# Expert phase with a gathered-row path: dot products of fetched expert rows on the Vector engine, their output buffer, and the ring of row buffers around them

A Trainium2 kernel in raw Bass, reviewed for correctness before it was run.

## The reference

~~~python
import math
import jax, jax.numpy as jnp
from jax import lax
import numpy as np
D_MODEL = 1024
BATCH = 1
SEQ = 1024
DEPTH = 1
DEC_BATCH = 8
DEC_SEQ = 8
PAST_LEN = 1024
PAGE_SIZE = 128
DIL_GROUPS = ((128, 1), (512, 4), (2048, 16))
N_GROUPS = 3
N_SLOTS = 8
HEAD_DIM = 64
ATT_W = N_GROUPS * N_SLOTS * HEAD_DIM
ATT_OUT = N_SLOTS * HEAD_DIM
ROPE_THETA = 10000.0
BAND_BLOCK = 128
D_CONV = D_MODEL
CONV_WIDTH = 3
PEER_HEADS = 8
PEER_N_KEYS = 128
PEER_N_EXPERTS = PEER_N_KEYS * PEER_N_KEYS
PEER_D_KEY = 256
PEER_TOPK = 16
PEER_CHUNK = 128
LN_EPS = 1e-5
DEEPNORM_ALPHA = (2.0 * DEPTH) ** 0.25
DEEPNORM_BETA = (8.0 * DEPTH) ** -0.25
N_IN = 3 * ATT_W + 3 * D_CONV + 2 * D_MODEL
NEG_INF = -1e30
kernel_name = "dilated_conv_peer_hybrid_step"
def layer_norm(x, g, b):
    xf = x.astype(jnp.float32)
    mu = jnp.mean(xf, axis=-1, keepdims=True)
    var = jnp.mean(jnp.square(xf - mu), axis=-1, keepdims=True)
    y = (xf - mu) * lax.rsqrt(var + LN_EPS) * g.astype(jnp.float32) + b.astype(jnp.float32)
    return y.astype(x.dtype)
def rope(x, pos):
    half = HEAD_DIM // 2
    inv_freq = ROPE_THETA ** (-jnp.arange(half, dtype=jnp.float32) / half)
    ang = pos.astype(jnp.float32)[:, None] * inv_freq[None, :]
    cos = jnp.cos(ang)[:, None, None, :]
    sin = jnp.sin(ang)[:, None, None, :]
    xf = x.astype(jnp.float32)
    x1, x2 = xf[..., :half], xf[..., half:]
    return jnp.concatenate([x1 * cos - x2 * sin, x2 * cos + x1 * sin], axis=-1).astype(x.dtype)
def mixer_projections(x, pos, w_in):
    n, s, _ = x.shape
    z = jnp.einsum('nsd,de->nse', x, w_in)
    bounds = [ATT_W, 2 * ATT_W, 3 * ATT_W, 3 * ATT_W + D_CONV, 3 * ATT_W + 2 * D_CONV,
              3 * ATT_W + 3 * D_CONV, 3 * ATT_W + 3 * D_CONV + D_MODEL]
    q, k, v, c_in, c_b, c_c, g_a, g_c = jnp.split(z, bounds, axis=-1)
    q = rope(q.reshape(n, s, N_GROUPS, N_SLOTS, HEAD_DIM), pos)
    k = rope(k.reshape(n, s, N_GROUPS, N_SLOTS, HEAD_DIM), pos)
    v = v.reshape(n, s, N_GROUPS, N_SLOTS, HEAD_DIM)
    u = c_c * c_in
    return q, k, v, u, c_b, g_a, g_c
def dilated_band_attention(q, k, v, dil, span):
    n, s, h, c = q.shape
    m = s // dil
    nb = -(-m // BAND_BLOCK)
    mp = nb * BAND_BLOCK
    def to_blocks(a):
        a = a.reshape(n, m, dil, h, c).transpose(0, 2, 1, 3, 4)
        a = jnp.pad(a, ((0, 0), (0, 0), (0, mp - m), (0, 0), (0, 0)))
        return a.reshape(n, dil, nb, BAND_BLOCK, h, c).astype(jnp.float32)
    qb, kb, vb = to_blocks(q), to_blocks(k), to_blocks(v)
    def with_prev(a):
        prev = jnp.pad(a, ((0, 0), (0, 0), (1, 0), (0, 0), (0, 0), (0, 0)))[:, :, :nb]
        return jnp.concatenate([prev, a], axis=3)
    kk, vv = with_prev(kb), with_prev(vb)
    scores = jnp.einsum('brnqhc,brnkhc->brnhqk', qb, kk) * (c ** -0.5)
    qi = jnp.arange(BAND_BLOCK)[:, None]
    ki = jnp.arange(2 * BAND_BLOCK)[None, :]
    dist = BAND_BLOCK + qi - ki
    in_band = (dist >= 0) & (dist <= span)
    has_prev = (jnp.arange(nb) > 0)[:, None, None] | (ki >= BAND_BLOCK)[None]
    mask = in_band[None] & has_prev
    scores = jnp.where(mask[:, None], scores, NEG_INF)
    mx = jnp.max(scores, axis=-1, keepdims=True)
    p = jnp.exp(scores - mx)
    den = jnp.sum(p, axis=-1, keepdims=True)
    out = jnp.einsum('brnhqk,brnkhc->brnqhc', p / den, vv)
    lse = (mx + jnp.log(den))[..., 0]
    out = out.reshape(n, dil, mp, h, c)[:, :, :m].transpose(0, 2, 1, 3, 4).reshape(n, s, h, c)
    lse = lse.transpose(0, 1, 2, 4, 3).reshape(n, dil, mp, h)[:, :, :m].transpose(0, 2, 1, 3).reshape(n, s, h)
    return out, lse
def dilated_cached_attention(q, k_all, v_all, n_prev, dil, span):
    t = q.shape[1]
    c = q.shape[-1]
    idx = n_prev + jnp.arange(t)[:, None] - dil * jnp.arange(span + 1)[None, :]
    valid = idx >= 0
    idx = jnp.maximum(idx, 0)
    kg = jnp.take(k_all, idx, axis=1).astype(jnp.float32)
    vg = jnp.take(v_all, idx, axis=1).astype(jnp.float32)
    scores = jnp.einsum('nthc,ntjhc->nthj', q.astype(jnp.float32), kg) * (c ** -0.5)
    scores = jnp.where(valid[None, :, None, :], scores, NEG_INF)
    mx = jnp.max(scores, axis=-1, keepdims=True)
    p = jnp.exp(scores - mx)
    den = jnp.sum(p, axis=-1, keepdims=True)
    out = jnp.einsum('nthj,ntjhc->nthc', p / den, vg)
    lse = (mx + jnp.log(den))[..., 0]
    return out, lse
def combine_groups(outs, lses, dtype):
    w = jax.nn.softmax(jnp.stack(lses, axis=0), axis=0)
    o = jnp.einsum('gnsh,gnshc->nshc', w, jnp.stack(outs, axis=0))
    n, s = o.shape[0], o.shape[1]
    return o.reshape(n, s, ATT_OUT).astype(dtype)
def short_conv(u_ext, conv_w):
    t = u_ext.shape[1] - (CONV_WIDTH - 1)
    z = u_ext[:, 0:t] * conv_w[0]
    for j in range(1, CONV_WIDTH):
        z = z + u_ext[:, j:j + t] * conv_w[j]
    return z
def peer_ffn(h, peer_w_q, peer_keys_1, peer_keys_2, peer_u, peer_v):
    n, s, d = h.shape
    tok = h.reshape(n * s, d)
    n_tok = n * s
    n_pad = -(-n_tok // PEER_CHUNK) * PEER_CHUNK
    tok = jnp.pad(tok, ((0, n_pad - n_tok), (0, 0)))
    half = PEER_D_KEY // 2
    k1 = peer_keys_1.astype(jnp.float32)
    k2 = peer_keys_2.astype(jnp.float32)
    def block(xc):
        qy = jnp.einsum('cd,de->ce', xc, peer_w_q).astype(jnp.float32)
        qy = qy.reshape(xc.shape[0], PEER_HEADS, PEER_D_KEY)
        s1 = jnp.einsum('chk,nk->chn', qy[..., :half], k1)
        s2 = jnp.einsum('chk,nk->chn', qy[..., half:], k2)
        v1, i1 = lax.top_k(s1, PEER_TOPK)
        v2, i2 = lax.top_k(s2, PEER_TOPK)
        cand = (v1[..., :, None] + v2[..., None, :]).reshape(xc.shape[0], PEER_HEADS, PEER_TOPK * PEER_TOPK)
        cid = (i1[..., :, None] * PEER_N_KEYS + i2[..., None, :]).reshape(xc.shape[0], PEER_HEADS, PEER_TOPK * PEER_TOPK)
        sc, pos = lax.top_k(cand, PEER_TOPK)
        eid = jnp.take_along_axis(cid, pos, axis=-1)
        g = jax.nn.softmax(sc, axis=-1)
        u = jnp.take(peer_u, eid, axis=0)
        act = jax.nn.gelu(jnp.einsum('cd,chkd->chk', xc, u).astype(jnp.float32), approximate=False)
        vv = jnp.take(peer_v, eid, axis=0)
        return jnp.einsum('chk,chkd->cd', (g * act).astype(xc.dtype), vv)
    out = lax.map(block, tok.reshape(n_pad // PEER_CHUNK, PEER_CHUNK, d))
    return out.reshape(n_pad, d)[:n_tok].reshape(n, s, d)
def finish_layer(x, y_att, z_conv, c_b, g_a, g_c, w_branch_attn, w_branch_conv, w_out,
                 ln1_g, ln1_b, peer_w_q, peer_keys_1, peer_keys_2, peer_u, peer_v, ln2_g, ln2_b):
    br_a = jnp.einsum('nse,ed->nsd', y_att, w_branch_attn)
    br_c = jnp.einsum('nse,ed->nsd', c_b * z_conv, w_branch_conv)
    merged = jax.nn.sigmoid(g_a) * br_a + jax.nn.sigmoid(g_c) * br_c
    mix = jnp.einsum('nsd,de->nse', merged, w_out)
    h = layer_norm(DEEPNORM_ALPHA * x + mix, ln1_g, ln1_b)
    f = peer_ffn(h, peer_w_q, peer_keys_1, peer_keys_2, peer_u, peer_v)
    return layer_norm(DEEPNORM_ALPHA * h + f, ln2_g, ln2_b)
def setup_inputs(seed: int = 0) -> dict:
    key = jax.random.key(seed)
    ks = jax.random.split(key, 24)
    def nrm(k, shape, scale):
        return jax.random.normal(k, shape, jnp.float32) * scale
    x_prompt = nrm(ks[0], (BATCH, SEQ, D_MODEL), 1.0)
    x_sample = nrm(ks[1], (DEC_BATCH, DEC_SEQ, D_MODEL), 1.0)
    cache_kv_w128 = nrm(ks[2], (DEPTH, DEC_BATCH, min(128, PAST_LEN), 2, N_SLOTS, HEAD_DIM), 1.0)
    cache_kv_w512 = nrm(ks[3], (DEPTH, DEC_BATCH, min(512, PAST_LEN), 2, N_SLOTS, HEAD_DIM), 1.0)
    cache_kv_w2048 = nrm(ks[4], (DEPTH, DEC_BATCH, min(2048, PAST_LEN), 2, N_SLOTS, HEAD_DIM), 1.0)
    state_conv = nrm(ks[5], (DEPTH, DEC_BATCH, CONV_WIDTH - 1, D_CONV), 1.0)
    w_qk = nrm(ks[6], (DEPTH, D_MODEL, 2 * ATT_W), D_MODEL ** -0.5)
    w_v = nrm(ks[7], (DEPTH, D_MODEL, ATT_W), D_MODEL ** -0.5 * DEEPNORM_BETA)
    w_rest = nrm(ks[8], (DEPTH, D_MODEL, 3 * D_CONV + 2 * D_MODEL), D_MODEL ** -0.5)
    w_in = jnp.concatenate([w_qk, w_v, w_rest], axis=-1)
    conv_w = nrm(ks[9], (DEPTH, CONV_WIDTH, D_CONV), CONV_WIDTH ** -0.5)
    w_branch_attn = nrm(ks[10], (DEPTH, ATT_OUT, D_MODEL), ATT_OUT ** -0.5)
    w_branch_conv = nrm(ks[11], (DEPTH, D_CONV, D_MODEL), D_CONV ** -0.5)
    w_out = nrm(ks[12], (DEPTH, D_MODEL, D_MODEL), D_MODEL ** -0.5 * DEEPNORM_BETA)
    ln1_g = 1.0 + nrm(ks[13], (DEPTH, D_MODEL), 0.05)
    ln1_b = nrm(ks[14], (DEPTH, D_MODEL), 0.02)
    peer_w_q = nrm(ks[15], (DEPTH, D_MODEL, PEER_HEADS * PEER_D_KEY), D_MODEL ** -0.5)
    peer_keys_1 = nrm(ks[16], (DEPTH, PEER_N_KEYS, PEER_D_KEY // 2), (PEER_D_KEY // 2) ** -0.5)
    peer_keys_2 = nrm(ks[17], (DEPTH, PEER_N_KEYS, PEER_D_KEY // 2), (PEER_D_KEY // 2) ** -0.5)
    peer_u = nrm(ks[18], (DEPTH, PEER_N_EXPERTS, D_MODEL), D_MODEL ** -0.5)
    peer_v = nrm(ks[19], (DEPTH, PEER_N_EXPERTS, D_MODEL), DEEPNORM_BETA)
    ln2_g = 1.0 + nrm(ks[20], (DEPTH, D_MODEL), 0.05)
    ln2_b = nrm(ks[21], (DEPTH, D_MODEL), 0.02)
    return {"x_prompt": x_prompt, "x_sample": x_sample,
            "cache_kv_w128": cache_kv_w128, "cache_kv_w512": cache_kv_w512,
            "cache_kv_w2048": cache_kv_w2048, "state_conv": state_conv,
            "w_in": w_in, "conv_w": conv_w, "w_branch_attn": w_branch_attn,
            "w_branch_conv": w_branch_conv, "w_out": w_out, "ln1_g": ln1_g, "ln1_b": ln1_b,
            "peer_w_q": peer_w_q, "peer_keys_1": peer_keys_1, "peer_keys_2": peer_keys_2,
            "peer_u": peer_u, "peer_v": peer_v, "ln2_g": ln2_g, "ln2_b": ln2_b}
def reference(x_prompt, x_sample, cache_kv_w128, cache_kv_w512, cache_kv_w2048, state_conv,
              w_in, conv_w, w_branch_attn, w_branch_conv, w_out, ln1_g, ln1_b,
              peer_w_q, peer_keys_1, peer_keys_2, peer_u, peer_v, ln2_g, ln2_b):
    caches = (cache_kv_w128, cache_kv_w512, cache_kv_w2048)
    seq = x_prompt.shape[1]
    dec_seq = x_sample.shape[1]
    pos_p = jnp.arange(seq)
    pos_s = PAST_LEN + jnp.arange(dec_seq)
    xp, xs = x_prompt, x_sample
    kv_p = [[], [], []]
    kv_s = [[], [], []]
    conv_p = []
    conv_s = []
    for layer in range(DEPTH):
        tail = (w_branch_attn[layer], w_branch_conv[layer], w_out[layer], ln1_g[layer], ln1_b[layer],
                peer_w_q[layer], peer_keys_1[layer], peer_keys_2[layer], peer_u[layer], peer_v[layer],
                ln2_g[layer], ln2_b[layer])
        q, k, v, u, c_b, g_a, g_c = mixer_projections(xp, pos_p, w_in[layer])
        outs, lses = [], []
        for gi, (win, dil) in enumerate(DIL_GROUPS):
            o, lse = dilated_band_attention(q[:, :, gi], k[:, :, gi], v[:, :, gi], dil, win // dil)
            outs.append(o)
            lses.append(lse)
            keep = min(win, seq)
            kv_p[gi].append(jnp.stack([k[:, seq - keep:, gi], v[:, seq - keep:, gi]], axis=2))
        y_att = combine_groups(outs, lses, xp.dtype)
        u_ext = jnp.pad(u, ((0, 0), (CONV_WIDTH - 1, 0), (0, 0)))
        z_conv = short_conv(u_ext, conv_w[layer])
        conv_p.append(u_ext[:, u_ext.shape[1] - (CONV_WIDTH - 1):])
        xp_next = finish_layer(xp, y_att, z_conv, c_b, g_a, g_c, *tail)
        q, k, v, u, c_b, g_a, g_c = mixer_projections(xs, pos_s, w_in[layer])
        outs, lses = [], []
        for gi, (win, dil) in enumerate(DIL_GROUPS):
            buf = caches[gi][layer]
            n_prev = buf.shape[1]
            k_all = jnp.concatenate([buf[:, :, 0], k[:, :, gi]], axis=1)
            v_all = jnp.concatenate([buf[:, :, 1], v[:, :, gi]], axis=1)
            o, lse = dilated_cached_attention(q[:, :, gi], k_all, v_all, n_prev, dil, win // dil)
            outs.append(o)
            lses.append(lse)
            n_all = k_all.shape[1]
            kv_s[gi].append(jnp.stack([k_all[:, n_all - n_prev:], v_all[:, n_all - n_prev:]], axis=2))
        y_att = combine_groups(outs, lses, xs.dtype)
        u_ext = jnp.concatenate([state_conv[layer].astype(u.dtype), u], axis=1)
        z_conv = short_conv(u_ext, conv_w[layer])
        conv_s.append(u_ext[:, u_ext.shape[1] - (CONV_WIDTH - 1):])
        xs_next = finish_layer(xs, y_att, z_conv, c_b, g_a, g_c, *tail)
        xp, xs = xp_next, xs_next
    return (xp, xs,
            jnp.stack(kv_p[0]), jnp.stack(kv_p[1]), jnp.stack(kv_p[2]), jnp.stack(conv_p),
            jnp.stack(kv_s[0]), jnp.stack(kv_s[1]), jnp.stack(kv_s[2]), jnp.stack(conv_s))
_drawn_inputs = setup_inputs
def setup_inputs(seed=0):
    import zlib
    import numpy as np
    out = dict(_drawn_inputs(seed))
    spreads = {}
    factors = {'ln2_b': 2.755}
    for name, (base, spread) in spreads.items():
        noise = np.random.default_rng([zlib.crc32(name.encode()), seed]).standard_normal(out[name].shape)
        drawn = base * np.exp(spread * noise) if base else spread * noise
        out[name] = __import__('jax').numpy.asarray(drawn.astype(out[name].dtype))
    for name, factor in factors.items():
        out[name] = (out[name] * factor).astype(out[name].dtype)
    return out
~~~

## The kernel before

This version failed with a data race:

~~~text
RaceCondition: Single-core race (core 0)
WRITE(junk) without proper synchronization with prior op WRITE(junk) which is DVE instruction #2945, but this WRITE is only synchronized with DVE instructions through #2943.
Prior Instruction I-16978 : DVE TENSOR_TENSOR_REDUCE wait:S[urow_in0]>=16 out=[dt.float32@junk_set:[[1024, 128], [1, 1024]], dt.float32@dots_set:[[16, 128], [1, 1]]] in=[dt.float32@u_row_set:[[6144, 128], [1, 1024]], dt.float32@h_row_set:[[2048, 128], [1, 1024]], 0, 1] isa_opcode=174 verify=True op_name=TENSOR_TENSOR_REDUCE rd1_en=True subdim=0 shape=CustomDveShape.TTSS imm2=0.0 row=2 perf_max=0 stateful=False 
Current Instruction I-16980 : DVE TENSOR_TENSOR_REDUCE wait:S[urow_in1]>=16 out=[dt.float32@junk_set:[[1024, 128], [1, 1024]], dt.float32@dots_set+1:[[16, 128], [1, 1]]] in=[dt.float32@u_row_set+1024:[[6144, 128], [1, 1024]], dt.float32@h_row_set:[[2048, 128], [1, 1024]], 0, 1] isa_opcode=174 verify=True op_name=TENSOR_TENSOR_REDUCE rd1_en=True subdim=0 shape=CustomDveShape.TTSS imm2=0.0 row=2 perf_max=0 stateful=False 
~~~

Parts that the change does not touch are left out, as marked.

~~~python
import math
from contextlib import ExitStack
import numpy as np
import concourse.bass as bass
from concourse import mybir
from concourse.alu_op_type import AluOpType as ALU
ACT = mybir.ActivationFunctionType
F32 = mybir.dt.float32
F32R = mybir.dt.float32r
BF16 = mybir.dt.bfloat16
U32 = mybir.dt.uint32
AX = mybir.AxisListType
P = 128
D = 1024
KD = D // P
SEQ = 1024
DB, DS = 8, 8
NS = DB * DS
T = SEQ + NS
NT = (T + P - 1) // P
PT = SEQ // P
SLOTS, HD, NG = 8, 64, 3
AW = SLOTS * HD
ATT_W = NG * AW
SP = SLOTS // 2
GROUPS = ((128, 1), (512, 4), (2048, 16))
PREV = (128, 512, 1024)
CHUNKS = ((0, 384), (384, 384), (768, 320))
ALPHA = 2.0 ** 0.25
EPS = 1e-5
SCALE = HD ** -0.5
HEADS, KEYS, TOPK = 8, 128, 16
NEG = -1e30
LOW = -3.0e38
C_CONV = 3 * ATT_W
GTILES = 4
TA = GTILES * P
TB = T - TA
HCHUNKS = ((0, TA), (TA, TB // 2), (TA + TB // 2, TB // 2))
# ... lines 40 to 49 left out
def load_x(nc, io, k):
    with ExitStack() as c:
        xin = c.enter_context(nc.sbuf_tensor("xin", [P, 2, D], F32))
        ps = c.enter_context(nc.psum_tensor("x_ps", [P, 2, D], F32))
        x_in = [nc.alloc_semaphore(f"x_in{b}") for b in range(2)]
        x_turned, x_hi, x_lo = (nc.alloc_semaphore(n) for n in ("x_turned", "x_hi", "x_lo"))
        consts = nc.alloc_semaphore("consts_in")
# ... lines 57 to 95 left out
def prompt_attn(nc, io, k):
    W3 = NG * P
    MW = (2 + 5 + PT) * P
    MOFF = (0, 2 * P, 7 * P, MW)
    units = [(i, h) for i in range(PT) for h in range(2)]
    NU = len(units)
# ... lines 102 to 107 left out
    NCA, NCD = (len(chunks) + 1) // 2, len(chunks) // 2
# ... lines 109 to 112 left out
    with ExitStack() as c:
        def sb(n, s, d=F32):
            return c.enter_context(nc.sbuf_tensor(n, s, d))
        def sem(n):
            return nc.alloc_semaphore(n)
# ... lines 118 to 128 left out
        with nc.sbuf_tensor("w_parts_k", [P, 2, KD, W3], F32R) as w2:
            pass
        S = sb("S", [P, 2, MW])
        PTs = sb("PTs", [P, MW])
        ps = c.enter_context(nc.psum_tensor("a_ps", [P, 8, 512], F32))
# ... lines 134 to 160 left out
        ZT = 3 * NT
# ... lines 162 to 251 left out
        def _(dve):
# ... lines 253 to 258 left out
            with dve.Fori(0, SP) as s:
# ... lines 260 to 266 left out
                for r in range(3):
                    for t in range(NT):
# ... lines 269 to 282 left out
                        t4 = tmp[:n, t % 2].rearrange("p (h a c) -> p h a c", a=2, c=32)
                        dve.tensor_tensor(t4, z4, cos[:n, t].unsqueeze(1).unsqueeze(1).to_broadcast([n, 2 * NG, 2, 32]), ALU.mult)
                        for a in range(2):
                            m = dve.tensor_tensor(out[:, :, a], z4[:, :, 1 - a],
                                                  sin[:n, t, a].unsqueeze(1).to_broadcast([n, 2 * NG, 32]), ALU.mult)
                        m.then_inc(z_free, 1)
                        dve.drain()
                        dve.tensor_tensor(out, out, t4, ALU.add).then_inc(rot_done, 1)
                def mask_scores(u):
                    i, h = units[u]
# ... lines 293 to 295 left out
                    for g, first in key_tiles(i):
                        w = (i + 1 - first) * P
                        m = dve.tensor_tensor_reduce(S[:, b, off:off + w], psS[:, off:off + w],
                                                     mask[:, MOFF[g + 1] - w:MOFF[g + 1]], SCALE, LOW,
                                                     ALU.add, ALU.max, m3[:, b, g:g + 1])
                        off += w
                    m.then_inc(s_free, 1)
# ... lines 303 to 308 left out
                def normalise(u):
# ... lines 310 to 314 left out
                    dve.tensor_scalar(Os[:, i % 2, h * HD:(h + 1) * HD],
                                      ps[:, 6 + b, :HD],
                                      rden[:, b:b + 1], None, ALU.mult).then_inc(o_normed, 1)
                mask_scores(0)
                for u in range(NU):
# ... lines 320 to 407 left out
def sample_attn(nc, io, k):
    CT = 9
    NEW = NG * DS
    W = CT * P + NEW
    COL = [0] + [P + NEW + P * j for j in range(CT - 1)]
    R = SLOTS * DS
    with ExitStack() as c:
        def sb(n, s, d=F32):
            return c.enter_context(nc.sbuf_tensor(n, s, d))
        def sem(n):
            return nc.alloc_semaphore(n)
        C = sb("cache", [P, 2, CT, 2 * AW])
        new = sb("new", [NEW, 2, 3, AW])
        KT = sb("KT", [P, SP, W])
        QB = sb("QB", [P, NG, SP * 80])
        S = sb("Ss", [R, W])
# ... lines 424 to 427 left out
        O = sb("O", [2 * DS, 2, AW])
        att = sb("att_new", [P, SP, NS])
        OT = 5 * R
        ps = c.enter_context(nc.psum_tensor("b_ps", [P, 8, 512], F32))
# ... lines 432 to 444 left out
        NA, ND = (CT + 1) // 2, CT // 2
# ... lines 446 to 509 left out
        def _(dve):
# ... lines 511 to 519 left out
            def step(b, x, more):
                dve.wait_ge(s_ready, b + 1)
                dve.memset(tick[:], 0.0)
                dve.tensor_tensor_reduce(S[:], flat[:R, S0:S0 + W], mask[:], SCALE, LOW, ALU.add, ALU.max, mx[:])
                dve.drain()
                dve.tensor_scalar(nm[:], mx[:], -1.0, None, ALU.mult).then_inc(sm_ready, 1)
                if more:
                    copy_keys(b + 1, 1 - x, [1, 3])
                dve.wait_ge(p_exp, b + 1)
                dve.reciprocal(rden[:], den[:])
                dve.drain()
                dve.tensor_scalar(S[:], S[:], rden[:], None, ALU.mult).then_inc(p_ready, 1)
                if more:
                    copy_keys(b + 1, 1 - x, range(5, CT, 2))
# ... lines 534 to 617 left out
def conv_gates(nc, io, k):
    UNITS = (0, 2, 1, 3, 4)
    NU, NC = len(UNITS), len(CHUNKS)
    NST = 2 * DB
    CS = NST + 3
    AJ, DJ = 3 * NC, 2 * NC
    with ExitStack() as c:
        def sb(n, s, d=F32):
            return c.enter_context(nc.sbuf_tensor(n, s, d))
        def sem(n):
            return nc.alloc_semaphore(n)
# ... lines 629 to 635 left out
        ps = c.enter_context(nc.psum_tensor("c_ps", [P, 8, 512], F32))
# ... lines 637 to 699 left out
        def _(dve):
# ... lines 701 to 703 left out
            with dve.Fori(0, KD // 2) as q:
# ... lines 705 to 708 left out
                for i in range(2 * NU):
# ... lines 710 to 713 left out
                    if m == 1:
# ... lines 715 to 718 left out
                        for x, (a, w) in enumerate(CHUNKS):
                            dve.wait_ge(z_ready, q * (2 * NU * NC) + (NC * i + x + 1 + 2 * NC))
                            src = ps[:, (i % 2) * NC + x]
                            w0 = min(w, SEQ - a)
                            o = dve.tensor_tensor(up[:, 2 + a:2 + a + w0], src[:, :w0], ci[:, a:a + w0], ALU.mult)
                            if w0 < w:
                                o = dve.tensor_tensor(us[:, :, 2:], src[:, w0:w].rearrange("p (b t) -> p b t", b=DB),
                                                      ci[:, SEQ:].rearrange("p (b t) -> p b t", b=DB), ALU.mult)
                            o.then_inc(z_dve, 1)
                        dve.drain()
                        zs = z[:, SEQ:].rearrange("p (b t) -> p b t", b=DB)
                        tap = [csj[:, NST + x:NST + x + 1] for x in range(3)]
                        dve.tensor_scalar(z[:, :SEQ], up[:, 0:SEQ], tap[0], None, ALU.mult)
                        dve.tensor_scalar(zs, us[:, :, 0:DS], tap[0], None, ALU.mult)
                        for x in (1, 2):
                            dve.drain()
                            dve.scalar_tensor_tensor(out=z[:, :SEQ], in0=up[:, x:x + SEQ], scalar=tap[x],
                                                     in1=z[:, :SEQ], op0=ALU.mult, op1=ALU.add)
                            dve.scalar_tensor_tensor(out=zs, in0=us[:, :, x:x + DS], scalar=tap[x], in1=zs,
                                                     op0=ALU.mult, op1=ALU.add)
                        dve.tensor_copy(ulast[:, bass.ds(j, 1), 0:2], up[:, SEQ:].unsqueeze(1))
                        dve.tensor_copy(ulast[:, bass.ds(j, 1), 2:].rearrange("p o (b t) -> p (o b) t", t=2), us[:, :, DS:])
                        dve.drain()
                    if m == 2:
                        for x, (a, w) in enumerate(CHUNKS):
                            dve.wait_ge(z_ready, q * (2 * NU * NC) + (NC * i + x + 1 + 2 * NC))
                            dve.tensor_tensor(z[:, a:a + w], ps[:, (i % 2) * NC + x, :w], z[:, a:a + w],
                                              ALU.mult).then_inc(z_dve, 1)
                        dve.drain()
                        dve.tensor_copy(k["cvh"][:, bass.ds(j, 1)], z[:].unsqueeze(1))
# ... lines 749 to 777 left out
def branches(nc, io, k):
    KW = SP + KD
    NC = len(CHUNKS)
    with ExitStack() as c:
        def sb(n, s, d=F32):
            return c.enter_context(nc.sbuf_tensor(n, s, d))
        def sem(n):
            return nc.alloc_semaphore(n)
# ... lines 786 to 791 left out
        ps = c.enter_context(nc.psum_tensor("r_ps", [P, 8, 512], F32))
# ... lines 793 to 842 left out
        def _(dve):
# ... lines 844 to 852 left out
            def merge(j, x, turn):
                dve.wait_ge(gate_in[x], (turn + 1) * 16)
                dve.wait_ge(mg_free, j + 1)
                for y, (a, w) in enumerate(CHUNKS):
                    dve.wait_ge(br_ready, j * NC + (y + 1 + 2 * NC))
                    dve.tensor_tensor(mg[:, x, a:a + w], ps[:, y, :w], gate[:, x, 0, a:a + w], ALU.mult)
                    dve.tensor_tensor(tc[:, y, :w], ps[:, NC + y, :w], gate[:, x, 1, a:a + w], ALU.mult)
                    dve.drain()
                    dve.tensor_tensor(mg[:, x, a:a + w], mg[:, x, a:a + w], tc[:, y, :w], ALU.add).then_inc(br_done, 1)
            split(0, 0)
            with dve.Fori(0, (KD - 2) // 2) as q:
# ... lines 864 to 889 left out
class Norm:
    def __init__(self, nc, c, name, gain, bias):
        def sb(n, s):
            return c.enter_context(nc.sbuf_tensor(f"{name}_{n}", s, F32))
        def sem(n):
            return nc.alloc_semaphore(f"{name}_{n}")
# ... lines 896 to 910 left out
    def stats(self, dve, x, n, update):
        y = self.y[:n, x]
        dve.scalar_tensor_tensor(out=y, in0=self.res[:n, x], scalar=ALPHA, in1=update, op0=ALU.mult,
                                 op1=ALU.add).then_inc(self.summed, 1)
        dve.drain()
        for a in range(2):
# ... lines 917 to 922 left out
    def scale(self, dve, t, x, n):
# ... lines 924 to 926 left out
        dve.tensor_scalar(self.y[:n, x], self.y[:n, x], self.mv[:n, x, 0:1], self.rstd[:n, x:x + 1],
                          ALU.subtract, ALU.mult).then_inc(self.scaled, 1)
    def affine(self, pool, t, x, n):
        pool.wait_ge(self.scaled, t + 1)
        pool.tensor_tensor(self.y[:n, x], self.y[:n, x], self.gain[:n], ALU.mult)
        pool.drain()
        pool.tensor_tensor(self.y[:n, x], self.y[:n, x], self.bias[:n], ALU.add).then_inc(self.ready, 1)
def mix_ln1(nc, io, k):
    WB = 4
    with ExitStack() as c:
        def sb(n, s, d=F32):
            return c.enter_context(nc.sbuf_tensor(n, s, d))
        def sem(n):
            return nc.alloc_semaphore(n)
        N = Norm(nc, c, "n1", io["ln1_g"], io["ln1_b"])
# ... lines 942 to 945 left out
        ps = c.enter_context(nc.psum_tensor("m_ps", [P, 2, 2, D], F32))
# ... lines 947 to 1062 left out
def retrieve(nc, io, k):
    K = TOPK
    NC = len(HCHUNKS)
    NU = 2 * HEADS
    with ExitStack() as c:
        def sb(n, s, d=F32):
            return c.enter_context(nc.sbuf_tensor(n, s, d))
        def sem(n):
            return nc.alloc_semaphore(n)
# ... lines 1072 to 1080 left out
        A, B = 4, 4
        NCAND = A * K + (K - A) * B
# ... lines 1083 to 1091 left out
        ps = c.enter_context(nc.psum_tensor("q_ps", [P, 8, 512], F32))
# ... lines 1093 to 1169 left out
        def _(pool):
# ... lines 1171 to 1184 left out
            def look_up(h, p):
# ... lines 1186 to 1191 left out
                for x in range(2):
                    pool.wait_ge(hot_ready, h * 2 + (x + 1))
                    pool.tensor_tensor(hot[:, x], hot[:, x], ixf[:, p, x].unsqueeze(2).to_broadcast([P, NT, K, K]),
                                       ALU.mult)
                    pool.drain()
                    pool.tensor_tensor(hot[:, x, :, :, :K // 2], hot[:, x, :, :, :K // 2], hot[:, x, :, :, K // 2:],
                                       ALU.add).then_inc(looked_up, 1)
            pool.wait_ge(consts, 48)
            for x in range(2):
# ... lines 1201 to 1203 left out
        def _(dve):
# ... lines 1205 to 1222 left out
            def top(h, p):
# ... lines 1224 to 1228 left out
                for row, rows, cols, at in ((0, A, K, 0), (A, K - A, B, A * K)):
                    m = dve.tensor_tensor(cand[:, :, at:at + rows * cols].rearrange("p t (a b) -> p t a b", b=cols),
                                          v[:, 0, :, row:row + rows].unsqueeze(3).to_broadcast([P, NT, rows, cols]),
                                          v[:, 1, :, :cols].unsqueeze(2).to_broadcast([P, NT, rows, cols]), ALU.add)
                m.then_inc(topped, 1)
                dve.tensor_copy(ixf[:, p], ix[:])
# ... lines 1235 to 1244 left out
                dve.drain()
                dve.tensor_scalar(first[:], hlf[:, p, 0], float(B), float(A * K - A * B), ALU.mult, ALU.add)
                dve.drain()
                dve.scalar_tensor_tensor(first[:], hlf[:, p, 0], float(K), first[:], ALU.mult, ALU.min)
                dve.drain()
                dve.tensor_tensor(hlf[:, p, 1], posf[:, 0], first[:], ALU.subtract).then_inc(pos_ready, 1)
            def finish(h, p):
                dve.wait_ge(e_done, h + 1)
                dve.tensor_reduce(tot[:], ex[:, p], AX.X, ALU.add)
                dve.drain()
                dve.reciprocal(rtot[:], tot[:])
                dve.drain()
                dve.tensor_tensor(sel[:, 2, :, bass.ds(h * K, K)], ex[:, p],
                                  rtot[:].unsqueeze(2).to_broadcast([P, NT, K]), ALU.mult)
                dve.wait_ge(looked_up, h * 2 + 2)
                dve.memset(tick[:], 0.0)
                for x in range(2):
                    dve.tensor_reduce(sel[:, x, :, bass.ds(h * K, K)], hot[:, x, :, :, :K // 2], AX.X, ALU.add)
                dve.drain()
                dve.sem_inc(hot_free, 1)
# ... lines 1265 to 1298 left out
GB = 64
GT = 4
def build_gates(nc, io, k):
    NB = TB // GB
    TILES = range(GTILES, NT)
    NTB = len(TILES)
    NGR = GB // GT
    RB = 4
    with ExitStack() as c:
        def sb(n, s, d=F32):
            return c.enter_context(nc.sbuf_tensor(n, s, d))
        def sem(n):
            return nc.alloc_semaphore(n)
# ... lines 1312 to 1317 left out
        ps = c.enter_context(nc.psum_tensor("g_ps", [P, 8, 512], F32))
# ... lines 1319 to 1347 left out
                               ACT.Copy).then_inc(t_done, 1)
            def step(b, x):
                for g in range(NGR):
                    if g == 0:
                        act.wait_ge(blk_free, b + 1)
                    act.wait_ge(g_ready, b * NGR + (g + 1 + RB))
                    act.activation(blk[:, x, :, g * GT:(g + 1) * GT].rearrange("p i t -> p t i"),
                                   ps[:, g % RB].rearrange("p (t i) -> p t i", t=GT), ACT.Copy).then_inc(g_done, 1)
            over_blocks(act, step)
        @block.vector
        def _(dve):
            dve.scalar_tensor_tensor(out=eidf[:], in0=sel[:, 0, :GTILES], scalar=float(KEYS), in1=sel[:, 1, :GTILES],
                                     op0=ALU.mult, op1=ALU.add)
            dve.tensor_copy(k["gsel"][:], sel[:, 2, :GTILES])
            dve.drain()
            dve.tensor_copy(k["eid"][:], eidf[:])
            dve.wait_ge(count_in, 16)
            dve.wait_ge(t_done, NTB)
            def step(b, x):
                for g in range(NGR):
                    dve.wait_ge(g_ready, b * NGR + (g + 1))
                    dve.tensor_tensor(hot[:, g % RB], count[:].unsqueeze(1).unsqueeze(1).to_broadcast([P, 2, GT, P]),
                                      selT[:, 0:2, bass.ds(b * GB + g * GT, GT)].unsqueeze(3).to_broadcast([P, 2, GT, P]),
                                      ALU.is_equal).then_inc(hot_ready, 1)
            over_blocks(dve, step)
        @block.gpsimd
        def _(pool):
            pool.wait_ge(t_done, NTB)
            def step(b, x):
                for g in range(NGR):
                    pool.wait_ge(hot_ready, b * NGR + (g + 1))
                    pool.tensor_tensor(hot[:, g % RB, 1], hot[:, g % RB, 1],
                                       selT[:, 2, bass.ds(b * GB + g * GT, GT)].unsqueeze(2).to_broadcast([P, GT, P]),
                                       ALU.mult).then_inc(hot_weighed, 1)
            over_blocks(pool, step)
        @block.tensor
        def _(pe):
            for y, t in enumerate(TILES):
                n = rows_of(t)
                if y >= 2:
                    pe.wait_ge(t_done, y - 1)
                for w in range(3):
                    m = pe.transpose(ps[:, 4 + y % 2, w * P:w * P + n], sel[:n, w, t], k["ident"][:n, :n])
                m.then_inc(t_ready, 1)
            pe.sem_inc(g_ready, RB)
            def step(b, x):
                for g in range(NGR):
                    pe.wait_ge(hot_weighed, b * NGR + (g + 1))
                    pe.wait_ge(g_done, b * NGR + (g + 1))
                    for y in range(GT):
                        m = pe.matmul(ps[:, g % RB, y * P:(y + 1) * P], hot[:, g % RB, 0, y], hot[:, g % RB, 1, y],
                                      start=True, stop=True)
                    m.then_inc(g_ready, 1)
            over_blocks(pe, step)
def experts(nc, io, k):
    NPAIR = KEYS // 2
    NB = TB // GB
    CW = TB // 2
    HB = 8
    NHB = GTILES * P // HB
    TAIL = 2
    RING = 6
    with ExitStack() as c:
        def sb(n, s, d=F32):
            return c.enter_context(nc.sbuf_tensor(n, s, d))
        def sem(n):
            return nc.alloc_semaphore(n)
        uraw, vraw = sb("u_raw", [P, 2, D]), sb("v_raw", [P, 2, D])
        uh, ul = sb("u_h", [P, KD, P], F32R), sb("u_l", [P, KD, P], F32R)
        vh, vl = sb("v_h", [P, 2, D], F32R), sb("v_l", [P, 2, D], F32R)
        ch, cl = sb("coef_h", [P, 4, TB], F32R), sb("coef_l", [P, 4, TB], F32R)
        gate = sb("x_gate", [P, 2, NB, 2, GB])
        tmp = sb("x_tmp", [P, 2, TB])
        acc = k["acc"]
        urow, vrow = sb("u_row", [P, RING, D]), sb("v_row", [P, RING, D])
        hrow, frow, junk = sb("h_row", [P, 2, D]), sb("f_row", [P, 2, D]), sb("junk", [P, D])
        dots, gelud, coef = sb("dots", [P, 2, HB]), sb("gelud", [P, 2, HB]), sb("g_coef", [P, 2, HB])
        eid = k["eid"][:].rearrange("p t c -> p (t c)")
        gsel = k["gsel"][:].rearrange("p t c -> p (t c)")
        ps = c.enter_context(nc.psum_tensor("e_ps", [P, 8, 512], F32))
        psT = ps[:, 0:2].rearrange("p b n -> p (b n)")
        u_in = [sem(f"u_in{x}") for x in range(2)]
        v_in = [sem(f"v_in{x}") for x in range(2)]
        gate_in = [sem(f"xg_in{x}") for x in range(2)]
        u_turned = sem("u_turned")
        u_hi, u_lo = sem("u_hi"), sem("u_lo")
        a_ready = sem("a_ready")
        gelu_done = sem("gelu_done")
        c_done = sem("c_done")
        v_hi, v_lo = sem("v_hi"), sem("v_lo")
        o_ready = sem("xo_ready")
        o_added = sem("o_added")
        urow_in = [sem(f"urow_in{x}") for x in range(RING)]
        vrow_in = [sem(f"vrow_in{x}") for x in range(RING)]
        hrow_in = [sem(f"hrow_in{x}") for x in range(2)]
        dotted, weighed = sem("dotted"), sem("weighed")
        row_gelu, row_coef = sem("row_gelu"), sem("row_coef")
        f_out = [sem(f"f_out{x}") for x in range(2)]
        block = c.enter_context(nc.Block())
        u_view = io["peer_u"][0].rearrange("(p i) d -> i p d", i=KEYS)
        v_view = io["peer_v"][0].rearrange("(p i) d -> i p d", i=KEYS)
        g_view = io["s_g"].rearrange("b p (i w) t -> i p b (w t)", w=2)
        def spans_of(p):
            return (2 * p, 2 * p + 1) if p < TAIL else (p + TAIL,)
        @block.sync
        def _(sp):
            def load_h(t):
                if t >= 2:
                    sp.wait_ge(dotted, P * (t - 1))
                sp.dma_start(hrow[:, t % 2], io["s_h"][t * P:(t + 1) * P]).then_inc(hrow_in[t % 2], 16)
            def store_f(t):
                sp.wait_ge(weighed, P * (t + 1))
                sp.dma_start(io["s_f"][t * P:(t + 1) * P], frow[:, t % 2]).then_inc(f_out[t % 2], 16)
            load_h(0)
            load_h(1)
            for p in range(NPAIR):
                for w in range(2):
                    e = 2 * p + w
                    if e >= 2:
                        sp.wait_ge(u_turned, e - 1)
                    sp.dma_start(uraw[:, w], u_view[e]).then_inc(u_in[w], 16)
                if p >= 2:
                    sp.wait_ge(c_done, 2 * (p - 1))
                sp.dma_start(gate[:, p % 2].rearrange("p b w t -> p b (w t)"), g_view[p]).then_inc(gate_in[p % 2], 16)
                for w in range(2):
                    if p >= 1:
                        sp.wait_ge(v_lo, 2 * (p - 1) + w + 1)
                    sp.dma_start(vraw[:, w], v_view[2 * p + w]).then_inc(v_in[w], 16)
                t, at = divmod(p, NPAIR // GTILES)
                if at == 4 and 1 <= t < GTILES - 1:
                    load_h(t + 1)
                if at == 4 and t >= 1:
                    store_f(t - 1)
            store_f(GTILES - 1)
            for x in range(2):
                sp.wait_ge(f_out[x], 16 * (GTILES // 2))
        @block.scalar
        def _(act):
            def split_u(e):
                act.wait_ge(u_turned, e + 1)
                if e >= 1:
                    act.wait_ge(a_ready, e)
                act.activation(uh[:], psT.rearrange("p (k n) -> p k n", k=KD), ACT.Copy).then_inc(u_hi, 1)
            def gelu(e):
                act.wait_ge(a_ready, e + 1)
                if e >= 2:
                    act.wait_ge(c_done, e - 1)
                act.activation(tmp[:, e % 2].rearrange("p (y n) -> p y n", y=2), ps[:, 2:4, :CW],
                               ACT.Gelu).then_inc(gelu_done, 1)
            def split_v(p):
                if p >= 1:
# ... lines 1499 to 1509 left out
                if p >= 1:
                    split_v(p - 1)
                gelu(2 * p)
                split_u(2 * p + 1)
                for s in (spans_of(p - 1) if p >= TAIL else ()):
                    if TAIL < s < NHB:
                        gelu_rows(s)
                if p < TAIL:
                    for s in spans_of(p):
                        gelu_rows(s)
                gelu(2 * p + 1)
                if p < NPAIR - 1:
                    split_u(2 * p + 2)
            split_v(NPAIR - 1)
        @block.gpsimd
        def _(pool):
            def coefs(e):
                p, w = divmod(e, 2)
                s = 2 * (p % 2) + w
                if w == 0:
                    pool.wait_ge(gate_in[p % 2], 16 * (p // 2 + 1))
                pool.wait_ge(gelu_done, e + 1)
                if p >= 2:
                    pool.wait_ge(o_ready, KD * (p - 1))
                t3 = tmp[:, w].rearrange("p (b t) -> p b t", t=GB)
                pool.tensor_tensor(t3, t3, gate[:, p % 2, :, w], ALU.mult)
                pool.drain()
                pool.tensor_copy(ch[:, s], tmp[:, w])
                pool.drain()
                pool.tensor_tensor(cl[:, s], tmp[:, w], ch[:, s].bitcast(F32), ALU.subtract).then_inc(c_done, 1)
            def fetch_u(r):
                if r >= RING:
                    pool.wait_ge(dotted, r - RING + 1)
                pool.indirect_dma_start(urow[:, r % RING], None, io["peer_u"][0],
                                        bass.IndirectOffsetOnAxis(ap=eid[:, r:r + 1], axis=0)).then_inc(urow_in[r % RING], 16)
            def fetch_v(r):
                if r >= RING:
                    pool.wait_ge(weighed, r - RING + 1)
                pool.indirect_dma_start(vrow[:, r % RING], None, io["peer_v"][0],
                                        bass.IndirectOffsetOnAxis(ap=eid[:, r:r + 1], axis=0)).then_inc(vrow_in[r % RING], 16)
            def fetch(s, half):
                for x in range(half * HB // 2, (half + 1) * HB // 2):
                    if s < NHB:
                        fetch_u(s * HB + x)
                    if s >= TAIL:
                        fetch_v((s - TAIL) * HB + x)
            for p in range(NPAIR):
                for w in range(2):
                    for s in spans_of(p):
                        fetch(s, w)
                    coefs(2 * p + w)
        @block.vector
        def _(dve):
            def split_u(e):
                dve.wait_ge(u_hi, e + 1)
                dve.tensor_tensor(ul[:], psT.rearrange("p (k n) -> p k n", k=KD), uh[:].bitcast(F32),
                                  ALU.subtract).then_inc(u_lo, 1)
            def split_v(p, w):
                dve.wait_ge(v_hi, 2 * p + w + 1)
                dve.tensor_tensor(vl[:, w], vraw[:, w], vh[:, w].bitcast(F32), ALU.subtract).then_inc(v_lo, 1)
            def add(p, d):
                out = acc[:, d].rearrange("p (y n) -> p y n", y=2)
                new = ps[:, 4 + 2 * (d % 2):6 + 2 * (d % 2), :CW]
                dve.wait_ge(o_ready, KD * p + d + 1)
                if p == 0:
                    dve.tensor_copy(out, new).then_inc(o_added, 1)
                else:
                    dve.tensor_tensor(out, new, out, ALU.add).then_inc(o_added, 1)
            def dot(s, x):
                r, t = s * HB + x, s * HB // P
                if r % P == 0:
                    dve.wait_ge(hrow_in[t % 2], 16 * (t // 2 + 1))
                if x == 0 and s >= 2:
                    dve.wait_ge(row_gelu, s - 1)
                dve.wait_ge(urow_in[r % RING], 16 * (r // RING + 1))
                dve.tensor_tensor_reduce(junk[:], urow[:, r % RING], hrow[:, t % 2], 1.0, 0.0, ALU.mult, ALU.add,
                                         dots[:, s % 2, x:x + 1]).then_inc(dotted, 1)
            def weigh(s, x):
                r, t = s * HB + x, s * HB // P
                f = frow[:, t % 2]
                dve.wait_ge(vrow_in[r % RING], 16 * (r // RING + 1))
                if r % P == 0:
                    if t >= 2:
                        dve.wait_ge(f_out[t % 2], 16 * (t // 2))
                    dve.tensor_scalar(f, vrow[:, r % RING], coef[:, s % 2, x:x + 1], None, ALU.mult).then_inc(weighed, 1)
                else:
                    dve.scalar_tensor_tensor(out=f, in0=vrow[:, r % RING], scalar=coef[:, s % 2, x:x + 1], in1=f,
                                             op0=ALU.mult, op1=ALU.add).then_inc(weighed, 1)
            def weights(s):
                dve.wait_ge(row_gelu, s + 1)
                dve.tensor_tensor(coef[:, s % 2], gelud[:, s % 2], gsel[:, s * HB:(s + 1) * HB],
                                  ALU.mult).then_inc(row_coef, 1)
            def rows(s, a, b):
                for x in range(a, b):
                    if s < NHB:
                        dot(s, x)
                    if s >= TAIL:
                        dve.drain()
                        weigh(s - TAIL, x)
                if b == HB and 1 <= s <= NHB:
                    weights(s - 1)
            split_u(0)
            for p in range(NPAIR):
                *first, last = spans_of(p)
                for s in first:
                    rows(s, 0, HB)
                if p >= 1:
                    split_v(p - 1, 0)
                    split_v(p - 1, 1)
                rows(last, 0, 1)
                if p >= 1:
                    add(p - 1, 0)
                split_u(2 * p + 1)
                for d in (1, 2, 3):
                    if p >= 1:
                        add(p - 1, d)
                    if d > 1:
                        rows(last, d - 1, d)
                rows(last, 3, 6)
                if p >= 1:
                    add(p - 1, 4)
                if p < NPAIR - 1:
                    split_u(2 * p + 2)
                for d in (5, 6, 7):
                    if p >= 1:
                        add(p - 1, d)
                    if d > 5:
                        rows(last, d, d + 1)
            for w in range(2):
                split_v(NPAIR - 1, w)
            for d in range(KD):
                add(NPAIR - 1, d)
        @block.tensor
        def _(pe):
            def turn(e):
                pe.wait_ge(u_in[e % 2], 16 * (e // 2 + 1))
                if e >= 1:
                    pe.wait_ge(u_lo, e)
                for j in range(KD):
                    m = pe.transpose(psT[:, j * P:(j + 1) * P], uraw[:, e % 2, j * P:(j + 1) * P], k["ident"][:])
                m.then_inc(u_turned, 1)
            def activations(e):
                pe.wait_ge(u_lo, e + 1)
                if e >= 1:
                    pe.wait_ge(gelu_done, e)
                for y in range(2):
                    for kk in range(KD):
                        m = split3(pe, ps[:, 2 + y, :CW], uh[:, kk], ul[:, kk], k["hBh"][:, kk, y * CW:(y + 1) * CW],
                                   k["hBl"][:, kk, y * CW:(y + 1) * CW], kk == 0, kk == KD - 1)
                m.then_inc(a_ready, 1)
            def values(p, half):
# ... lines 1661 to 1684 left out
def ln2_out(nc, io, k):
    with ExitStack() as c:
        def sem(n):
            return nc.alloc_semaphore(n)
        N = Norm(nc, c, "n2", io["ln2_g"], io["ln2_b"])
        stage = c.enter_context(nc.sbuf_tensor("f_stage", [P, 2, KD, P], F32))
        frow = c.enter_context(nc.sbuf_tensor("f_in_row", [P, 2, D], F32))
        ps = c.enter_context(nc.psum_tensor("f_ps", [P, 2, D], F32))
# ... lines 1693 to 1699 left out
        def _(sp):
            N.load(sp)
            for t in range(NT):
# ... lines 1703 to 1705 left out
                if t < GTILES:
                    sp.dma_start(frow[:n, x], io["s_f"][t * P:t * P + n]).then_inc(h_in[x], 16)
        def loaded(t):
            return sum(2 if u < GTILES else 1 for u in range(t % 2, t + 1, 2))
# ... lines 1710 to 1720 left out
        def _(dve):
            N.start(dve)
            def step(t, x, n):
                dve.wait_ge(y_stored, t + 1)
                dve.wait_ge(h_in[x], 16 * loaded(t))
                if t >= GTILES:
                    dve.wait_ge(f_ready, t - GTILES + 1)
                N.stats(dve, x, n, ps[:n, x] if t >= GTILES else frow[:n, x])
                N.scale(dve, t, x, n)
            over_tiles(dve, step)
# ... lines 1731 to 1752 left out
def program(nc, io, phases=99):
    def scratch(name, shape):
        io[name] = nc.dram_tensor(name, shape, F32).ap()
# ... lines 1756 to 1762 left out
    with ExitStack() as c:
        k = {"ident": c.enter_context(nc.sbuf_tensor("ident", [P, P], F32)),
             "cache_moved": c.enter_context(nc.semaphore("cache_moved"))}
# ... lines 1766 to 1772 left out
        with ExitStack() as mixer:
            for n in ("xTh", "xTl"):
                k[n] = mixer.enter_context(nc.sbuf_tensor(n, [P, KD, T], F32R))
# ... lines 1776 to 1778 left out
            with ExitStack() as conv:
                for n in ("cvh", "cvl"):
                    k[n] = conv.enter_context(nc.sbuf_tensor(n, [P, KD, T], F32R))
                phase(conv_gates)
                phase(branches)
        with ExitStack() as peer:
            for n in ("hBh", "hBl"):
                k[n] = peer.enter_context(nc.sbuf_tensor(n, [P, KD, TB], F32R))
            k["eid"] = peer.enter_context(nc.sbuf_tensor("eid", [P, GTILES, P], U32))
            k["gsel"] = peer.enter_context(nc.sbuf_tensor("gsel", [P, GTILES, P], F32))
            with ExitStack() as ret:
                for n in ("hAh", "hAl"):
                    k[n] = ret.enter_context(nc.sbuf_tensor(n, [P, KD, TA], F32R))
# ... lines 1792 to 1794 left out
                k["sel"] = ret.enter_context(nc.sbuf_tensor("sel", [P, 3, NT, P], F32))
                phase(retrieve)
                phase(build_gates)
            k["acc"] = peer.enter_context(nc.sbuf_tensor("acc", [P, KD, TB], F32))
# ... lines 1799 to 1804 left out
_INS = ["x_prompt", "x_sample", "cache_kv_w128", "cache_kv_w512", "cache_kv_w2048", "state_conv", "w_in", "conv_w",
        "w_branch_attn", "w_branch_conv", "w_out", "ln1_g", "ln1_b", "peer_w_q", "peer_keys_1", "peer_keys_2",
        "peer_u", "peer_v", "ln2_g", "ln2_b"]
_OUTS = [("o_y_prompt", (1, SEQ, D)), ("o_y_sample", (DB, DS, D)),
# ... lines 1809 to 1812 left out
def shape_constants():
# ... lines 1814 to 1836 left out
    return {"c_ident": np.eye(P, dtype=np.float32),
# ... lines 1838 to 1840 left out
            "c_count": np.tile(np.arange(P, dtype=np.float32), (P, 1))}
def kernel(**inputs):
# ... lines 1843 to 1848 left out
    for name in _INS:
        a = _np.ascontiguousarray(inputs[name])
        arrays[f"in_{name}_dram"] = a
        io[name] = nc.dram_tensor(f"in_{name}_dram", a.shape, _mybir.dt.from_np(a.dtype), kind="ExternalInput").ap()
    for name, a in shape_constants().items():
        arrays[f"in_{name}_dram"] = a
        io[name] = nc.dram_tensor(f"in_{name}_dram", a.shape, _mybir.dt.from_np(a.dtype), kind="ExternalInput").ap()
    for name, shape in _OUTS:
        io[name] = nc.dram_tensor(f"out_{name}_dram", shape, _mybir.dt.float32, kind="ExternalOutput").ap()
# ... lines 1858 to 1861 left out
~~~

## The change

The phase `experts` computes the expert layer densely for the later tokens, and by indirect row gathers for the first `GTILES` tiles of tokens. For each retrieved expert, a row of `peer_u` is fetched into a six-slot ring and multiplied with the token rows by `tensor_tensor_reduce`. Only the reduced value in `dots` is wanted. The change drops the shared scratch tile `junk` and writes the elementwise product back over the ring slot just read, so successive dot products no longer write one common buffer and 4 KiB per partition is freed.

~~~diff
--- before.py
+++ after.py
@@ -1419,9 +1419,9 @@
         gate = sb("x_gate", [P, 2, NB, 2, GB])
         tmp = sb("x_tmp", [P, 2, TB])
         acc = k["acc"]
         urow, vrow = sb("u_row", [P, RING, D]), sb("v_row", [P, RING, D])
-        hrow, frow, junk = sb("h_row", [P, 2, D]), sb("f_row", [P, 2, D]), sb("junk", [P, D])
+        hrow, frow = sb("h_row", [P, 2, D]), sb("f_row", [P, 2, D])
         dots, gelud, coef = sb("dots", [P, 2, HB]), sb("gelud", [P, 2, HB]), sb("g_coef", [P, 2, HB])
         eid = k["eid"][:].rearrange("p t c -> p (t c)")
         gsel = k["gsel"][:].rearrange("p t c -> p (t c)")
         ps = c.enter_context(nc.psum_tensor("e_ps", [P, 8, 512], F32))
@@ -1581,9 +1581,9 @@
                     dve.wait_ge(hrow_in[t % 2], 16 * (t // 2 + 1))
                 if x == 0 and s >= 2:
                     dve.wait_ge(row_gelu, s - 1)
                 dve.wait_ge(urow_in[r % RING], 16 * (r // RING + 1))
-                dve.tensor_tensor_reduce(junk[:], urow[:, r % RING], hrow[:, t % 2], 1.0, 0.0, ALU.mult, ALU.add,
+                dve.tensor_tensor_reduce(urow[:, r % RING], urow[:, r % RING], hrow[:, t % 2], 1.0, 0.0, ALU.mult, ALU.add,
                                          dots[:, s % 2, x:x + 1]).then_inc(dotted, 1)
             def weigh(s, x):
                 r, t = s * HB + x, s * HB // P
                 f = frow[:, t % 2]
~~~

## The check

The check is the build for the chip, then a run in the instruction-level simulator with its race detector on. The run must end, and the outputs must be finite and agree with the reference within bounds. The ways it can end:

A. it passes
B. a data race: two accesses to the same memory (SBUF, PSUM or DRAM) that nothing orders, a PSUM bank conflict among them
C. a semaphore race: a wait that different increments can meet, or an increment or clear that is not ordered with a wait and can change what the wait sees
D. deadlock or hang: instructions wait on each other for ever, whether the build finds the cycle, the simulator stops, or the run times out
E. NaN or inf turns up in an output or on the way
F. wrong values: finite, but they differ from the reference by more than the check allows
G. a read of memory that was never written or still holds another tile's data, or an access out of bounds
H. the build refuses the kernel: no space, an operand or instruction that the hardware rules do not allow, or a check of the builder such as low-precision accumulation
I. the chip stops the program with an error

## The review, before the run

**The new output buffer.** `dot` now writes `urow[:, r % RING]`, the slot it reads. Consecutive rows use different slots, so the reported write-after-write on `junk` is gone. The read follows the gather through `dve.wait_ge(urow_in[r % RING], 16 * (r // RING + 1))`. The next gather into the slot follows `pool.wait_ge(dotted, r - RING + 1)`, and that semaphore is raised by the instruction that does the write. Nothing reads the raw row again. Output and first input have the same shape and dtype, and other elementwise operations here already work in place.

**Other row buffers, found ordered.**
- `dots`: each `x` has its own column, and `dve.wait_ge(row_gelu, s - 1)` covers reuse.
- `hrow`: `load_h(t)` waits for `dotted >= P * (t - 1)`, which is the end of tile t-2.
- `frow`: a `dve.drain()` stands before every `weigh`, so each accumulation sees the previous one.
- `coef`: it is written at the end of `rows(s)` and read in `rows(s + 1)` after a drain.

**Gather order against ring depth (least trust).** The earlier run stopped at the second dot product, so the ring has never turned. `spans_of(0)` is `(0, 1)`, and the Pool loop is `for w in range(2): for s in spans_of(p): fetch(s, w)`, with four rows per `fetch`. At p = 0 the gathers are therefore issued as:

- `fetch(0, 0)`: rows 0, 1, 2, 3, with no wait.
- `fetch(1, 0)`: rows 8, 9, 10, 11.
- `coefs(0)`.
- `fetch(0, 1)`: rows 4, 5, 6, 7.

The Vector engine consumes in row order, since `rows(0, 0, HB)` runs rows 0 to 7 first. With `RING = 6`:

- Row 8 waits for `dotted >= 3`, and row 9 for `dotted >= 4`. Rows 0 to 3 supply both.
- Row 10 waits for `dotted >= 5`, which needs the dot product of row 4.
- Row 4 waits on `urow_in[4] >= 16`. Only rows 4, 10, 16 and so on raise that semaphore. Row 4's gather stands behind row 10's in the Pool stream.

Pool waits for the Vector engine at row 10, and the Vector engine waits for Pool at row 4. `dotted` stays at 4. No other engine raises either semaphore, so timing cannot release them. `coefs(0)` is never reached, and the other engines then run dry.

The wait `r - RING + 1` also presumes that row r-6 has already been gathered, which holds if gathers go out in ascending order. From p = 2 each pair has one span and the order is ascending. The fault lies in the two-span warm-up pairs.

**A second suspicion behind it.** `gelu_rows` is partly hidden but must need all eight dots of its span. At p = 0 ScalarE issues `gelu_rows(1)` before `split_u(2)`. The Vector engine runs rows 6 and 7 of span 1 only after its own `split_u(2)`, which waits for `u_hi >= 3`. That is another cycle.

The conditions also call `gelu_rows(3)` twice. It runs at p = 1 under `p < TAIL`, and at p = 2 because `TAIL < 3 < NHB`. That would put `row_gelu` one ahead of its waits. Neither place is reached.

**Whether something else comes first.** Four dot products complete before the stall, on four separate slots and four separate `dots` columns. Gathers 8 and 9 refill slots 2 and 3 after dots 2 and 3 have finished. `split_u(0)`, the first transposes and the first activations are chained by `u_turned`, `u_hi`, `u_lo` and `a_ready`. Space only shrinks. No uninitialised read appears before the stall, and numerics are never reached.

Chances: A 1%, B 4%, C 1%, D 91%, E 0.5%, F 1%, G 0.5%, H 0.5%, I 0.5%.

Forecast: D.

## The result

The version deadlocked.

~~~text
DeadlockException: Deadlock detected!
simulate(): machine quiescent with 20 timeline(s) still parked — deadlock:
  core 0 I-10014: parked on SemWait { wait: SyncWait { sync_type: semaphore, id: 146, ant_name: Some("v_lo"), wait_mode: sem_ge_imm, wait_value: Some(1), wait_reg: None }, receive_overhead_ns: 0 }
  core 0 I-10661: parked on SemWait { wait: SyncWait { sync_type: semaphore, id: 163, ant_name: Some("dotted"), wait_mode: sem_ge_imm, wait_value: Some(8), wait_reg: None }, receive_overhead_ns: 8 }
  core 0 I-10663: parked on DeviceAcquire { device: Engine { engine: Activation, component: WAIT_STAGE }, role: OTHER, parts: DeviceParts { mask: 65535, mode: 0 } }
  core 0 I-10665: parked on DeviceAcquire { device: Engine { engine: Activation, component: WAIT_STAGE }, role: OTHER, parts: DeviceParts { mask: 65535, mode: 0 } }
  core 0 I-10667: parked on DeviceAcquire { device: Engine { engine: Activation, component: WAIT_STAGE }, role: OTHER, parts: DeviceParts { mask: 65535, mode: 0 } }
  core 0 I-11954: parked on SemWait { wait: SyncWait { sync_type: semaphore, id: 163, ant_name: Some("dotted"), wait_mode: sem_ge_imm, wait_value: Some(5), wait_reg: None }, receive_overhead_ns: 8 }
  core 0 I-16986: parked on SemWait { wait: SyncWait { sync_type: semaphore, id: 153, ant_name: Some("urow_in4"), wait_mode: sem_ge_imm, wait_value: Some(16), wait_reg: None }, receive_overhead_ns: 7 }
  core 0 I-16988: parked on DeviceAcquire { device: Engine { engine: DVE, component: WAIT_STAGE }, role: OTHER, parts: DeviceParts { mask: 65535, mode: 0 } }
  core 0 I-16990: parked on DeviceAcquire { device: Engine { engine: DVE, component: WAIT_STAGE }, role: OTHER, parts: DeviceParts { mask: 65535, mode: 0 } }
  core 0 I-16992: parked on DeviceAcquire { device: Engine { engine: DVE, component: WAIT_STAGE }, role: OTHER, parts: DeviceParts { mask: 65535, mode: 0 } }
  core 0 I-16994: parked on DeviceAcquire { device: Engine { engine: DVE, component: WAIT_STAGE }, role: OTHER, parts: DeviceParts { mask: 65535, mode: 0 } }
  core 0 I-16996: parked on DeviceAcquire { device: Engine { engine: DVE, component: WAIT_STAGE }, role: OTHER, parts: DeviceParts { mask: 65535, mode: 0 } }
  core 0 I-16998: parked on DeviceAcquire { device: Engine { engine: DVE, component: WAIT_STAGE }, role: OTHER, parts: DeviceParts { mask: 65535, mode: 0 } }
  core 0 I-21337: parked on SemWait { wait: SyncWait { sync_type: semaphore, id: 141, ant_name: Some("u_lo"), wait_mode: sem_ge_imm, wait_value: Some(2), wait_reg: None }, receive_overhead_ns: 12 }
[cut]
~~~

## The repair

A later version passed the same check. Against the failing version:

~~~diff
--- before.py
+++ after.py
@@ -1505,23 +1505,20 @@
                 if s >= 2:
                     act.wait_ge(row_coef, s - 1)
                 act.activation(gelud[:, s % 2], dots[:, s % 2], ACT.Gelu).then_inc(row_gelu, 1)
             split_u(0)
             for p in range(NPAIR):
                 if p >= 1:
                     split_v(p - 1)
                 gelu(2 * p)
                 split_u(2 * p + 1)
-                for s in (spans_of(p - 1) if p >= TAIL else ()):
-                    if TAIL < s < NHB:
-                        gelu_rows(s)
-                if p < TAIL:
-                    for s in spans_of(p):
+                for s in (*spans_of(p - 1)[-1:], *spans_of(p)[:-1]) if p else spans_of(0)[:-1]:
+                    if s < NHB:
                         gelu_rows(s)
                 gelu(2 * p + 1)
                 if p < NPAIR - 1:
                     split_u(2 * p + 2)
             split_v(NPAIR - 1)
         @block.gpsimd
         def _(pool):
             def coefs(e):
                 p, w = divmod(e, 2)
@@ -1548,21 +1545,24 @@
                 pool.indirect_dma_start(vrow[:, r % RING], None, io["peer_v"][0],
                                         bass.IndirectOffsetOnAxis(ap=eid[:, r:r + 1], axis=0)).then_inc(vrow_in[r % RING], 16)
             def fetch(s, half):
                 for x in range(half * HB // 2, (half + 1) * HB // 2):
                     if s < NHB:
                         fetch_u(s * HB + x)
                     if s >= TAIL:
                         fetch_v((s - TAIL) * HB + x)
             for p in range(NPAIR):
+                *first, last = spans_of(p)
+                for s in first:
+                    fetch(s, 0)
+                    fetch(s, 1)
                 for w in range(2):
-                    for s in spans_of(p):
-                        fetch(s, w)
+                    fetch(last, w)
                     coefs(2 * p + w)
         @block.vector
         def _(dve):
             def split_u(e):
                 dve.wait_ge(u_hi, e + 1)
                 dve.tensor_tensor(ul[:], psT.rearrange("p (k n) -> p k n", k=KD), uh[:].bitcast(F32),
                                   ALU.subtract).then_inc(u_lo, 1)
             def split_v(p, w):
                 dve.wait_ge(v_hi, 2 * p + w + 1)
~~~

## Which parts matter

Each of these was run through the same check:

- only the part of the repair at lines 1514 to 1518 (from `for s in (spans_of(p - 1) if p >= TAIL else ()):`) of the failing version: deadlocked, as before
- only the part of the repair at lines 1557 to 1559 (from `for w in range(2):`) of the failing version: deadlocked, as before

## Why

**Where the fault sits.** The changed output operand is not involved. The deadlock is in the Pool stream, which the change leaves as it was:

`for w in range(2):`
`for s in spans_of(p):`
`fetch(s, w)`

`spans_of(0)` is `(0, 1)`, and each `fetch` covers four rows. Pool's order at p = 0 is therefore rows 0–3, rows 8–11, `coefs(0)`, then rows 4–7. The earlier version stopped on a race at the second dot product, so it never got this far.

**How the message comes about.**
- The Vector engine runs `rows(0, 0, HB)`, which takes rows 0 to 7 in ascending order. It finishes rows 0–3, so `dotted` is 4.
- Pool issues rows 8 and 9, whose waits are `dotted >= 3` and `>= 4`. Row 10 needs `r - RING + 1` = 5. This is the park at `dotted`, wait value 5.
- The fifth increment is the dot product of row 4. Its wait, `dve.wait_ge(urow_in[r % RING], 16 * (r // RING + 1))`, is `urow_in4 >= 16`. This is the park on `urow_in4`.
- That semaphore is raised by row 4's gather, which stands behind row 10's in Pool's stream. The cycle closes.

The other parks shown follow from it. `dotted >= 8`, with Activation instructions queued behind it, fits `gelu_rows(0)`, whose wait line is left out. `u_lo >= 2` needs the Vector engine's `split_u(1)`, which comes after `rows(last, 0, 1)`. `v_lo >= 1` is the sync engine's load of `vraw` at p = 1, w = 0.

**A second cycle behind the first.** At p = 0 the old ScalarE loop runs `gelu_rows(0)` and `gelu_rows(1)` before `gelu(1)` and `split_u(2)`.

The Vector engine has done 8 + 6 = 14 dot products when it reaches its own `split_u(2)`, which waits for `u_hi >= 3`. Rows 6 and 7 of span 1 come after it. If `gelu_rows(1)` waits for 16 dot products, as the value 8 for span 0 suggests, ScalarE waits for dot products that lie behind a Vector wait. That wait is met only by ScalarE's later `split_u(2)`.

**What the part-runs decide.** The Pool part alone deadlocked, and so did the ScalarE part alone. Both are needed. With only the ScalarE part, the row 4 / row 10 cycle is untouched. With only the Pool part, the `split_u(2)` cycle remains. The messages of those two runs are not shown, so the second attribution rests on the code.

**How the repair cures it.**
- Pool now fetches both halves of every earlier span before the last one, so rows go out in ascending order. Row 4 is issued with no wait, well before row 10.
- ScalarE now handles the last span of a pair one pair later: at p = 0 only `gelu_rows(0)`, at p = 1 spans 1 and 2, at p = 2 span 3. No wait is removed except with the duplicate `gelu_rows(3)` call, so this is a cure and not a silencing.

The same ScalarE lines also stop a double call. The old conditions run `gelu_rows(3)` at p = 1 and again at p = 2, putting `row_gelu` one ahead. By the code, none of the failing runs reached that, and it is not what hung. From p = 2 on, each pair has one span, so the Pool lines change no order there.

## On a chip

It would hang on a chip too: both waits are semaphore waits in fixed per-engine program order, and no timing can meet either one. This rests on the code and on the Trainium skill's "Debugging Trainium Hangs", which lists an unsatisfiable set of semaphore waits as a cause of hangs.

## The review in hindsight

The review was right in letter and in cause. The step that decided it was writing out Pool's issue order at p = 0 beside the Vector engine's consuming order: "Row 4's gather stands behind row 10's in the Pool stream." Its numbers, `dotted >= 5` against `urow_in[4] >= 16`, are two of the waits in the tool's list.

It did not stop at the first cycle. The `gelu_rows(1)` / `split_u(2)` suspicion agrees with the run in which the Pool part of the repair alone still deadlocked. The double call of `gelu_rows(3)` also follows from the visible conditions and is gone in the repaired loop, though no run showed its effect. No real flaw stands out.

## What to carry to other kernels

When a ring slot is reused under a wait such as `r - RING + 1`, write out the producer's issue order and the consumer's order side by side. The wait assumes that older rows have already been issued, and interleaving spans by halves breaks that once the run-ahead over a row not yet issued reaches the ring depth. After a race is fixed, trace on past the point where the former run stopped, because the code behind it may never have executed. When one cycle is found, check the remaining engine pairs too: here each half of the repair alone still deadlocked.
